# Transformer trunk with sparse attention, gated linear attention and two MLPs

A Trainium2 kernel in Tile, and a series of changes to it. Each change is traced through the code, then its result is given.

The kernel runs a 256-token, 2048-wide trunk through sparse attention, an MLP, gated linear attention and a second MLP, with the residual kept in the four `xs` tiles. Matmul operands are split into an F32R high part and a remainder, so a projection in `mode_a` issues three matmuls per 128-row step into each of two `pacc` tiles. The main code issues the projections, while much of the evacuation, normalisation and attention is in generators that `W.tick()` steps between matmuls. `Plan` keeps a modelled clock per engine and counts the slots of tags such as `aux`, `acc`, `op`, `t4`, `qT`, `p` and `pT`, and a generator resumes only when the slots it names are free. Tags without such a count, such as `junk`, `sums` and `nb0`, rely on their own or their pool's `bufs` and on the order in which the code is emitted.

## The inputs

The reference program's inputs, by name, type and shape:

~~~text
x: float32 [1, 256, 2048]
norm_mix: float32 [2, 2048]
norm_mlp: float32 [2, 2048]
mlp_w_up: float32 [2, 2048, 8192]
mlp_w_down: float32 [2, 8192, 2048]
nsa_w_in: float32 [1, 2048, 5168]
nsa_w_out: float32 [1, 2048, 2048]
nsa_q_norm: float32 [1, 128]
nsa_k_norm: float32 [1, 3, 128]
nsa_cmp_pe: float32 [1, 2, 32, 128]
nsa_cmp_w1: float32 [1, 2, 4096, 128]
nsa_cmp_w2: float32 [1, 2, 128, 128]
gla_w_in: float32 [1, 2048, 6160]
gla_w_gate_up: float32 [1, 16, 1024]
gla_b_gate: float32 [1, 1024]
gla_o_norm: float32 [1, 512]
gla_w_out: float32 [1, 2048, 2048]
swa_w_in: float32 [0, 2048, 2560]
swa_w_out: float32 [0, 2048, 2048]
swa_q_norm: float32 [0, 64]
swa_k_norm: float32 [0, 64]
swa_sinks: float32 [0, 32]
~~~

## The kernel

This version passes the check below. Parts that the changes do not touch are left out, as marked.

~~~python
import math
from contextlib import ExitStack
import numpy as np
import concourse.bass as bass
import concourse.tile as tile
from concourse import mybir
from concourse._compat import with_exitstack
F32 = mybir.dt.float32
F32R = mybir.dt.float32r
U8 = mybir.dt.uint8
AF = mybir.ActivationFunctionType
ALU = mybir.AluOpType
AX = mybir.AxisListType
P = 128
T = 256
NT = 2
D = 2048
KT = 16
NB = 4
DFF = 8192
EPS = 1e-6
NEG = -1e30
SCALE = P ** -0.5
GELU_C = math.sqrt(2.0 / math.pi)
class Plan:
    MARGIN = 250.0
    def __init__(self):
        self.t = {"pe": 0.0, "act": 0.0, "dve": 0.0, "pool": 0.0}
        self.done = {}
        self.slots = {}
        self.held = {}
        self.streams = []
    def key(self, ap):
        return ap.tensor.name
    def ready(self, *aps):
        return max([self.done.get(self.key(x), 0.0) for x in aps], default=0.0) + self.MARGIN
    def run(self, eng, cost, outs, ins):
        t = max([self.t[eng], self.t["pe"]] + [self.done.get(self.key(x), 0.0) + 60.0 for x in ins
                                               if x is not None and not isinstance(x, (int, float))])
        if eng == "pe":
            t = max([self.t["pe"]] + [self.done.get(self.key(x), 0.0) + 60.0 for x in ins])
        self.t[eng] = t + cost
        for o in outs:
            self.done[self.key(o)] = self.t[eng]
        return self.t[eng]
    def pool(self, tag, n):
        self.slots[tag] = [0.0] * n
    def can(self, needs):
        return all(sum(f <= self.t["pe"] for f in self.slots[tag]) >= n for tag, n in needs.items())
    def take(self, tag, ap):
        s = self.slots[tag]
        i = min(range(len(s)), key=lambda j: s[j])
        assert s[i] < 1e12, tag
        s[i] = 1e13
        self.held[self.key(ap)] = (tag, i)
    def give(self, ap, t=None):
        tag, i = self.held.pop(self.key(ap))
        self.slots[tag][i] = (self.t["pe"] if t is None else t) + 100.0
    def spawn(self, gen):
        s = {"gen": gen, "ready": 0.0, "need": {}, "done": False}
        self.streams.append(s)
        self._step(s)
        return s
    def _step(self, s):
        try:
            r = next(s["gen"])
            s["ready"], s["need"] = r if isinstance(r, tuple) else (r, {})
        except StopIteration:
            s["done"] = True
            self.streams.remove(s)
    def tick(self, slack=2500.0):
        taken = set()
        for s in list(self.streams):
            if max(self.t["act"], self.t["dve"]) > self.t["pe"] + slack:
                return
            if s["ready"] <= self.t["pe"]:
                if not (taken & set(s["need"])) and self.can(s["need"]):
                    self._step(s)
                else:
                    taken |= {tag for tag, n in s["need"].items() if not self.can({tag: n})}
    def drain(self, s):
        while not s["done"]:
            before = [(id(q), q["ready"], q["need"]) for q in self.streams]
            self.tick(1e9)
            if before == [(id(q), q["ready"], q["need"]) for q in self.streams]:
                self.t["pe"] += 50.0
                self.stuck = getattr(self, "stuck", 0) + 1
                assert self.stuck < 40000, [(q["gen"].__name__, q["gen"].gi_frame.f_lineno, q["ready"] - self.t["pe"], q["need"]) for q in self.streams] + [(k, v) for k, v in self.slots.items()]
    def wait(self, needs):
        while not all(sum(f < 1e12 for f in self.slots[tag]) >= n for tag, n in needs.items()):
            self.tick(1e9)
            self.t["pe"] += 50.0
            self.stuck = getattr(self, "stuck", 0) + 1
            assert self.stuck < 40000, (needs, [(q["gen"].__name__, q["gen"].gi_frame.f_lineno, q["ready"] - self.t["pe"], q["need"]) for q in self.streams] + [(k, v) for k, v in self.slots.items()])
@with_exitstack
def trunk_kernel(ctx: ExitStack, tc: tile.TileContext, a: dict, out: bass.AP):
    nc = tc.nc
    PS = bass.MemoryType.PSUM
    ctx.enter_context(tc.manual_schedule())
    W = Plan()
    uid = [0]
    def nm(s):
        uid[0] += 1
        return f"{s}_{uid[0]}"
    const = ctx.enter_context(tc.tile_pool(name="const", bufs=1))
    xpool = ctx.enter_context(tc.tile_pool(name="xpool", bufs=1))
    opool = ctx.enter_context(tc.tile_pool(name="opool", bufs=7))
    wraw = ctx.enter_context(tc.tile_pool(name="wraw", bufs=3))
    wsp = ctx.enter_context(tc.tile_pool(name="wsp", bufs=3))
    small = ctx.enter_context(tc.tile_pool(name="small", bufs=2))
    zpool = ctx.enter_context(tc.tile_pool(name="zpool", bufs=1))
    pacc = ctx.enter_context(tc.tile_pool(name="pacc", bufs=4, space=PS))
    paux = ctx.enter_context(tc.tile_pool(name="paux", bufs=4, space=PS))
    W.pool("aux", 4)
    W.pool("acc", 4)
    W.pool("op", 7)
    def free(ap):
        n = 1
        for d in ap.shape[1:]:
            n *= d
        return n
    def in_psum(ap):
        return W.key(ap).startswith("ps")
    def mm(dst, lhsT, rhs, **kw):
        n = free(rhs)
        if lhsT.dtype == F32R:
            c = n / 2.4 + 3 if n >= 128 else 107.0
        else:
            c = max(4 * n / 2.4 + 3, 214.0)
        W.run("pe", c, [dst], [lhsT, rhs])
        nc.tensor.matmul(dst, lhsT, rhs, skip_group_check=True, **kw)
    def transpose(dst, src, idn):
        W.run("pe", 56.0 if src.dtype == F32R else 110.0, [dst], [src])
        nc.tensor.transpose(dst, src, idn)
    def act(dst, src, func, bias=None, scale=None, acc=None):
        c = free(src) * 0.833 + (60 if in_psum(src) else 100)
        kw = {}
        outs = [dst]
        ins = [src]
        for k, v in (("bias", bias), ("scale", scale)):
            if v is not None:
                kw[k] = v
                if not isinstance(v, float):
                    c += 95
                    ins.append(v)
        if acc is not None:
            kw["accum_out"] = acc
            outs.append(acc)
            c += 95
        W.run("act", c, outs, ins)
        nc.scalar.activation(dst, src, func, **kw)
    def copy(dst, src):
        W.run("act", free(src) * 0.833 + (60 if in_psum(src) else 100), [dst], [src])
        nc.scalar.copy(dst, src)
    def tt(dst, x, y, op):
        W.run("dve", free(dst) * 1.042 + 75, [dst], [x, y])
        nc.vector.tensor_tensor(dst, x, y, op=op)
    def stt(dst, x, s, y, op0, op1):
        W.run("dve", free(dst) * 1.042 + 75, [dst], [x, s, y])
        nc.vector.scalar_tensor_tensor(dst, x, s, y, op0=op0, op1=op1)
    def ts(dst, x, s1, s2, op0, op1=None):
        W.run("dve", free(dst) * (1.042 if in_psum(x) else 0.53) + 100, [dst], [x, s1, s2])
        if op1 is None:
            nc.vector.tensor_scalar(dst, x, s1, None, op0=op0)
        else:
            nc.vector.tensor_scalar(dst, x, s1, s2, op0=op0, op1=op1)
    def vcopy(dst, src):
        W.run("dve", free(dst) * (1.042 if in_psum(src) else 0.53) + 75, [dst], [src])
        nc.vector.tensor_copy(dst, src)
    def reduce(dst, src, op, negate=False):
        W.run("dve", free(src) * 1.042 + 75, [dst], [src])
        nc.vector.tensor_reduce(dst, src, axis=AX.X, op=op, negate=negate)
    def recip(dst, src):
        W.run("dve", free(dst) * 8.3 + 75, [dst], [src])
        nc.vector.reciprocal(dst, src)
    def rpow(dst, src):
        W.run("pool", 2000.0, [dst], [src])
        nc.gpsimd.tensor_tensor(dst, src, mhalf[:src.shape[0], :free(src)], op=ALU.pow)
    def evac_split(hi, lo, src, scale):
        act(hi, src, AF.Copy, scale=scale)
        stt(lo, src, scale, hi.bitcast(F32), ALU.mult, ALU.subtract)
    def aux(shape, dtype=F32):
        t = paux.tile(shape, dtype, tag="aux", name=nm("psx"))
        W.take("aux", t)
        return t
    def acc():
        W.wait({"acc": 2})
        r = []
        for _ in range(NT):
            t = pacc.tile([P, 512], F32, tag="acc", name=nm("psa"))
            W.take("acc", t)
            r.append(t)
        return r
    def give(*aps):
        for x in aps:
            W.give(x, max(W.t["act"], W.t["dve"], W.t["pe"]))
    def slotted(pool, tag, n):
        W.pool(tag, n)
        def alloc(shape, dtype=F32):
            t = pool.tile(list(shape), dtype, tag=tag, name=nm(tag), bufs=n)
            W.take(tag, t)
            return t
        return alloc
    def operand():
        W.wait({"op": 1})
        t = opool.tile([P, 4, 2, T], F32R, tag="op", name=nm("op"))
        W.take("op", t)
        return t
    cid = const.tile([P, P + 4 * KT], F32, name="cid")
# ... lines 210 to 212 left out
    mhalf = const.tile([P, 8], F32, name="mhalf")
    nc.gpsimd.memset(mhalf, -0.5)
    xs = [xpool.tile([P, NT, 512], F32, name=f"xs{n}") for n in range(NB)]
    class Weights:
        AHEAD = 2
        def __init__(self, units):
            self.units = units
            self.raws = {}
            self.parts = {}
            self.loaded = 0
            self.cut = 0
            self.used = 0
        def load(self):
# ... lines 226 to 229 left out
            raw = wraw.tile([P, 2048], F32, tag="raw", name=nm("raw"))
# ... lines 231 to 239 left out
        def split(self):
# ... lines 241 to 246 left out
            if m is None:
                src = raw[:, half * 1024:(half + 1) * 1024]
                hi = wsp.tile([P, 1024], F32R, tag="wh", name=nm("wh"))
                lo = wsp.tile([P, 1024], F32R, tag="wl", name=nm("wl"))
# ... lines 251 to 253 left out
            else:
                rv = raw[:, :KT * m].rearrange("p (k m) -> p k m", m=m)[:, 8 * half:8 * half + 8, :]
                w = wsp.tile([P, 8, 2, m], F32R, tag="wh", name=nm("wh"))
# ... lines 257 to 260 left out
            if half == 1:
                del self.raws[u]
                self.load()
        def next(self):
            while self.cut <= self.used + self.AHEAD and self.cut < 2 * len(self.units):
                self.split()
            r = self.parts.pop(self.used)
            self.used += 1
            return r
    units = []
    for b in range(10):
        units += [(a["nsa_in"][b, kg], None) for kg in range(4)]
        if b == 3:
            units.append((a["nsa_gate"], 48))
    for half in range(2):
        units += [(a["nsa_out"][n, 2 * half + j], None) for n in range(NB) for j in range(2)]
    def mlp_units(layer):
        u = [(a["mlp_up"][layer, f], None) for f in range(8)]
        for c in range(8):
            if c < 7:
                u += [(a["mlp_up"][layer, 8 * (c + 1) + f], None) for f in range(8)]
            u += [(a["mlp_down"][layer, c, n, j], None) for n in range(NB) for j in range(2)]
        return u
    units += mlp_units(0)
    units.append((a["gla_lr"], 16))
    units += [(a["gla_in"][b, kg], None) for b in range(12) for kg in range(4)]
    units += [(a["gla_out"][n, kg], None) for n in range(NB) for kg in range(4)]
    units += mlp_units(1)
    weights = Weights(units)
    def mode_a(op, ps, kts, before=None):
        k0, k1 = kts[0], kts[-1]
        for i in range(0, len(kts), 2):
# ... lines 293 to 297 left out
            for t in range(NT):
                for j, kt in enumerate(pair):
                    wh = hi[:, j * 512:(j + 1) * 512]
                    wl = lo[:, j * 512:(j + 1) * 512]
                    o = op[kt // 4]
                    xh = o[:, kt % 4, 0, t * P:(t + 1) * P]
                    xl = o[:, kt % 4, 1, t * P:(t + 1) * P]
                    mm(ps[t], xh, wh, start=(kt == k0), stop=False)
                    mm(ps[t], xh, wl, start=False, stop=False)
                    mm(ps[t], xl, wh, start=False, stop=(kt == k1))
                W.tick()
    def gate_product(m, op, before=None):
        W.wait({"aux": 1})
        ps = aux([P, 512])
        for hf in range(2):
            w = weights.next()
            for k in range(8):
                kt = 8 * hf + k
                if before is not None:
                    before(kt)
                mm(ps[:2 * m, :], w[:, k, :, :].rearrange("p a m -> p (a m)"),
                   op[kt // 4][:, kt % 4, :, :].rearrange("p a b -> p (a b)"), start=(kt == 0), stop=(kt == KT - 1))
        ga = zpool.tile([P, T], F32, tag="junk", name=nm("ga"))
        copy(ga[:2 * m, :], ps[:2 * m, 0:T])
        gz = zpool.tile([P, T], F32, tag="gz", name=nm("gz"))
        tt(gz[:2 * m, :], ps[:2 * m, T:2 * T], ga[:2 * m, :], ALU.add)
        give(ps)
        W.tick()
        return gz
    def transposed(src, cols):
        pt = aux([P, 2, NT, P])
        for j, c in enumerate(cols):
            for t in range(NT):
                transpose(pt[:, j, t, :], src[:, t, c:c + P], ident)
        return pt
    class Prep:
        def __init__(self, which):
            self.which = which
            self.op = [None] * NB
            self.st = [None] * NB
            self.ss = small.tile([P, NT, NB], F32, tag="ss", name=nm("ss"))
        def start(self, n):
            self.st[n] = W.spawn(self.block(n))
        def block(self, n):
# ... lines 342 to 344 left out
            for jj in range(2):
                yield 0.0, {"aux": 1}
                pt = transposed(xs[n], [(2 * jj + j) * P for j in range(2)])
                for j in range(2):
                    k = 2 * jj + j
                    g = gains[:, self.which, 4 * n + k:4 * n + k + 1]
                    evac_split(o[:, k, 0, :], o[:, k, 1, :], pt[:, j, :, :].rearrange("p t k -> p (t k)"), g)
                give(pt)
            self.sq[n] = W.spawn(self.squares(n))
        sq = {}
        def squares(self, n):
            for t in range(NT):
                yield 0.0
                junk = zpool.tile([P, 512], F32, tag="junk", name=nm("junk"))
                act(junk, xs[n][:, t, :], AF.Square, acc=self.ss[:, t, n:n + 1])
        def before(self, kt):
            if kt % 4 == 0 and not self.st[kt // 4]["done"]:
                W.drain(self.st[kt // 4])
        def free(self):
            for o in self.op:
                W.give(o)
        def mean(self):
            for n in range(NB):
                W.drain(self.sq[n])
            ms = small.tile([P, NT], F32, tag="ms", name=nm("ms"))
            reduce(ms, self.ss, ALU.add)
            ts(ms, ms, 1.0 / D, EPS, ALU.mult, ALU.add)
            return ms
        def rstd(self):
            r = small.tile([P, NT], F32, tag="rstd", name=nm("rstd"))
            rpow(r, self.mean())
            return r
    def mlp(prep, after, last):
        op = prep.op
        with tc.tile_pool(name="mlpz", bufs=2) as zp:
            def do_up(c):
                hts = []
                for f in range(8):
                    if f % 4 == 0:
                        if c % 2:
                            ht = operand()
                        else:
                            ht = zp.tile([P, 4, 2, T], F32R, tag="ht", name=nm("ht"))
                        hts.append(ht)
                    W.wait({"aux": 1})
                    ps = aux([P, 512])
                    for half in range(2):
                        hi, lo = weights.next()
                        for j in range(8):
                            kt = 8 * half + j
                            if c == 0 and f == 0:
                                prep.before(kt)
                            o = op[kt // 4]
                            mm(ps, hi[:, j * P:(j + 1) * P], o[:, kt % 4, :, :].rearrange("p a b -> p (a b)"),
                               start=(kt == 0), stop=False)
                            mm(ps[:, T:2 * T], lo[:, j * P:(j + 1) * P], o[:, kt % 4, 0, :], start=False,
                               stop=(kt == KT - 1))
                            if j % 4 == 3:
                                W.tick()
                    zt = zp.tile([P, T], F32, tag="zt", name=nm("zt"))
                    copy(zt, ps[:, 0:T])
                    zz = zp.tile([P, T], F32, tag="zz", name=nm("zz"))
                    tt(zz, ps[:, T:2 * T], zt, ALU.add)
                    give(ps)
                    zr = zp.tile([P, T], F32, tag="zr", name=nm("zr"))
# ... lines 410 to 413 left out
            def do_down(c, hts, r2):
                for n in range(NB):
                    ps = acc()
                    mode_a(hts, ps, list(range(8)))
                    for t in range(NT):
                        stt(xs[n][:, t, :], ps[t], r2[:, t:t + 1], xs[n][:, t, :], ALU.mult, ALU.add)
                        if last and c == 7:
                            nc.sync.dma_start(out[t * P:(t + 1) * P, n * 512:(n + 1) * 512], xs[n][:, t, :])
                    give(*ps)
                    if c == 7 and after is not None:
# ... lines 424 to 428 left out
            r2 = small.tile([P, NT], F32, tag="r2", name=nm("r2"))
# ... lines 430 to 435 left out
                cur = nxt
    def nsa(prep, after):
        op = prep.op
        G, HPG = 4, 4
        with tc.tile_pool(name="nsa1", bufs=1) as s1, tc.tile_pool(name="nsa2", bufs=1) as s2:
            t4 = slotted(s2, "t4", 2)
            qtile = slotted(s2, "qT", 4)
            ptile = slotted(s2, "p", 2)
            pttile = slotted(s2, "pT", 2)
            rtile = slotted(s2, "rope", 1)
            cst = {}
            def constants():
                identr = s1.tile([P, P], F32R, name="identr")
                vcopy(identr, ident)
                maskf = t4([P, 288])
                nc.gpsimd.dma_start(maskf, a["nsa_mask"])
                maskr = s1.tile([P, 288], F32R, name="maskr")
                cs = zpool.tile([P, NT, 2, 32], F32, tag="gz", name="cs")
                nc.gpsimd.dma_start(cs, a["rope_tok"])
                csc = s1.tile([64, 2, 32], F32, name="csc")
                nc.gpsimd.dma_start(csc, a["rope_cmp"])
                gb = s1.tile([P, 4, 32], F32, name="gb")
                nc.gpsimd.dma_start(gb, a["nsa_g"][:, 0:32].partition_broadcast(P))
                gcol = s1.tile([P, 4], F32, name="gcol")
                nc.gpsimd.dma_start(gcol, a["nsa_gT"])
                nc.gpsimd.memset(gcol[0:32, :], 1.0)
                w2 = s1.tile([P, 2, P], F32, name="w2")
                nc.gpsimd.dma_start(w2, a["cmp_w2"])
                pe = s1.tile([P, 2, 32], F32, name="pe")
                nc.gpsimd.dma_start(pe, a["cmp_pe"])
                stack = s1.tile([96, 48], F32, name="stack")
                nc.gpsimd.dma_start(stack, a["gate_stack"])
                vsel = s1.tile([48, 2], F32, name="vsel")
                nc.gpsimd.dma_start(vsel, a["cmp_sel"])
                cst.update(identr=identr, maskr=maskr, gcol=gcol, w2=w2, pe=pe, stack=stack, vsel=vsel,
                           maskf=maskf, cs=cs, csc=csc, gb=gb)
            def tables():
                yield 12000.0
                cs, csc, gb = cst["cs"], cst["csc"], cst["gb"]
                vcopy(cst["maskr"], cst["maskf"])
                W.give(cst["maskf"], W.t["dve"])
                tabs = {}
                for w in (0, 2, 3):
                    tb = s1.tile([P, 2, NT, 32], F32, name=f"tab{w}")
                    def bc(lo, hi):
                        return gb[:, w, lo:hi].unsqueeze(1).to_broadcast([P, NT, hi - lo])
                    tt(tb[:, 0, :, :], cs[:, :, 0, :], bc(0, 32), ALU.mult)
# ... lines 483 to 486 left out
                tabc = s1.tile([64, 2, 32], F32, name="tabc")
# ... lines 488 to 491 left out
            def factors():
                rstd = prep.rstd()
                r2d = s1.tile([P, NT], F32, name="r2d")
                tt(r2d, rstd, rstd, ALU.mult)
                ts(r2d, r2d, 1.0 / P, None, ALU.mult)
                rhalf = s1.tile([P, NT], F32, name="rhalf")
                ts(rhalf, rstd, 0.5, None, ALU.mult)
                cst.update(rstd=rstd, r2d=r2d, rhalf=rhalf)
            kT = [s1.tile([P, 2, 528], F32R, name=f"kT{g}") for g in range(G)]
            vv = [s1.tile([P, 2, NT, 512], F32R, name=f"vv{i}") for i in range(2)]
            vC = s1.tile([48, G, P], F32R, name="vC")
            gt = s1.tile([P, NT, 48], F32, name="gt")
            def proj(before=None):
                ps = acc()
                mode_a(op, ps, list(range(KT)), before)
                return ps
            def normed(dst, ps):
                rstd, r2d = cst["rstd"], cst["r2d"]
                f = small.tile([P, NT, HPG], F32, tag="f", name=nm("f"))
# ... lines 511 to 514 left out
                for t in range(NT):
                    for h in range(HPG):
                        sq = zpool.tile([P, P], F32, tag="sq", name=nm("sq"), bufs=2)
# ... lines 518 to 522 left out
                f2 = small.tile([P, NT * HPG], F32, tag="f2", name=nm("f2"))
                rpow(f2, f.rearrange("p t h -> p (t h)"))
                yield W.ready(f2)
                fo = small.tile([P, NT, HPG], F32, tag="fo", name=nm("fo"))
# ... lines 527 to 532 left out
            def rope(tile_, tb):
# ... lines 534 to 537 left out
                def bc(w, lo, hi):
                    return tb[:, w, :, lo:hi].unsqueeze(2).to_broadcast([P, NT, nh, hi - lo])
# ... lines 540 to 542 left out
                tt(v[:, :, :, 0:32], ra, rb, ALU.add)
                W.give(rt, W.t["dve"])
            def keys(ps, g0):
                yield 0.0, {"t4": 1}
                kn = t4([P, NT, 512])
                yield from normed(kn, ps)
                for br in range(2):
# ... lines 550 to 560 left out
            def values(ps, v):
                for t in range(NT):
                    evac_split(v[:, 0, t, :], v[:, 1, t, :], ps[t], cst["rstd"][:, t:t + 1])
                    give(ps[t])
            def compress(ps, which):
                yield 0.0, {"t4": 2}
                kc = t4([P, NT, 512])
                kcT = t4([P, G, T])
                while "rstd" not in cst:
                    yield 0.0
# ... lines 571 to 573 left out
                for gg in range(2):
                    yield W.ready(kc), {"aux": 1}
                    pt = transposed(kc, [(2 * gg + j) * P for j in range(2)])
                    vcopy(kcT[:, 2 * gg:2 * gg + 2, :], pt.rearrange("p j t k -> p j (t k)"))
                    give(pt)
                W.give(kc)
                raws = []
                for u in range(2):
                    yield 0.0, {"pT": 1}
                    raw = pttile([P, 1024])
                    nc.sync.dma_start(raw, a["cmp_w1"][which, u])
                    W.done[W.key(raw)] = W.t["pe"] + 9000.0
                    raws.append(raw)
                yield 0.0, {"aux": 1}
                ph = aux([P, 512])
                for u in range(4):
                    yield W.ready(kcT), {"qT": 1}
                    blk = qtile([P, 8, G, 16])
                    nc.gpsimd.memset(blk[:, :, :, 15:16], 0.0)
                    W.run("pool", 300.0, [blk], [])
                    for g in range(G):
                        src = kcT[:, g, 8 * u:]
                        src = bass.AP(tensor=src.tensor, offset=src.offset,
                                      ap=[list(src.ap[0]), [1, 8], [16, 15]])
                        tt(blk[:, :, g, 0:15], src,
                           cst["pe"][:, which, 8 * u:8 * u + 8].unsqueeze(2).to_broadcast([P, 8, 15]), ALU.add)
                    if u == 3:
                        W.give(kcT, W.t["dve"])
                    yield W.ready(blk, raws[u])
                    for l in range(8):
                        mm(ph[:, 0:64], raws[u][:, l * P:(l + 1) * P],
                           blk[:, l, :, :].rearrange("p g c -> p (g c)"),
                           start=(u == 0 and l == 0), stop=(u == 3 and l == 7))
                        if l == 3:
                            yield 0.0
                    W.give(blk)
                    W.give(raws[u])
                    if u < 2:
                        yield 0.0, {"pT": 1}
                        raw = pttile([P, 1024])
                        nc.sync.dma_start(raw, a["cmp_w1"][which, u + 2])
                        W.done[W.key(raw)] = W.t["pe"] + 9000.0
                        raws.append(raw)
                sq = zpool.tile([P, 64], F32, tag="gl1", name=nm("gl"))
                act(sq, ph[:, 0:64], AF.Square)
                xh = zpool.tile([P, 64], F32, tag="gl2", name=nm("gl"))
                act(xh, ph[:, 0:64], AF.Copy, scale=0.5)
                W.give(ph, W.t["act"])
                yield W.ready(xh)
                ts(sq, sq, 2 * 0.044715, 2.0, ALU.mult, ALU.add)
                tt(sq, sq, xh, ALU.mult)
                yield W.ready(sq)
                th = zpool.tile([P, 64], F32, tag="gl3", name=nm("gl"))
                act(th, sq, AF.Tanh, scale=GELU_C)
                yield W.ready(th)
                ge = zpool.tile([P, 64], F32, tag="gl4", name=nm("gl"))
                stt(ge, th, 1.0, xh, ALU.add, ALU.mult)
                w2 = cst["w2"]
                if which == 0:
                    yield W.ready(ge), {"aux": 1}
                    pk = aux([P, 512])
                    mm(pk[:64, 0:P], ge, w2[:, 0, :], start=True, stop=True)
                    sqk = zpool.tile([64, P], F32, tag="sq", name=nm("sqk"), bufs=2)
                    ssk = small.tile([64, 1], F32, tag="ssk", name=nm("ssk"))
                    act(sqk, pk[:64, 0:P], AF.Square, acc=ssk)
                    kk = s1.tile([64, P], F32, name="kk")
# ... lines 640 to 643 left out
                    rk = small.tile([64, 1], F32, tag="rk", name=nm("rk"))
# ... lines 645 to 647 left out
                    ra = zpool.tile([64, 32], F32, tag="gl1", name=nm("rca"))
                    rb = zpool.tile([64, 32], F32, tag="gl2", name=nm("rcb"))
# ... lines 650 to 661 left out
                else:
                    ge3 = zpool.tile([P, G, 3, 16], F32, tag="sq", name="ge3", bufs=2)
# ... lines 664 to 666 left out
                    for g in range(G):
                        mm(pv[:48, g * P:(g + 1) * P], ge3[:, g, :, :].rearrange("p a c -> p (a c)"),
                           w2[:, 1, :], start=True, stop=True)
                    vh = ptile([48, 512], F32R)
                    copy(vh, pv[:48, :])
                    yield W.ready(vh)
                    vl = zpool.tile([48, 512], F32, tag="junk", name="vl")
                    tt(vl, pv[:48, :], vh.bitcast(F32), ALU.subtract)
                    W.give(pv, W.t["dve"])
                    ts(vl, vl, cst["vsel"][:, 1:2], None, ALU.mult)
                    stt(vC.rearrange("p g d -> p (g d)"), vh.bitcast(F32), cst["vsel"][:, 0:1], vl, ALU.mult, ALU.add)
                    W.give(vh, W.t["dve"])
            def gate():
                gz = gate_product(48, op)
                def rest():
                    yield W.ready(gz), {"aux": 1}
                    pt = aux([P, 512])
                    for t in range(NT):
                        mm(pt[:, t * 48:(t + 1) * 48], gz[:96, t * P:(t + 1) * P], cst["stack"], start=True, stop=True)
                    for t in range(NT):
                        act(gt[:, t, :], pt[:, t * 48:(t + 1) * 48], AF.Tanh, scale=cst["rhalf"][:, t:t + 1])
                    W.give(pt, W.t["act"])
                    yield W.ready(gt)
                    ts(gt, gt, 0.5, 0.5, ALU.mult, ALU.add)
                return W.spawn(rest())
            def queries(ps, g, heads):
                yield 0.0, {"t4": 1}
                qs = t4([P, NT, 512])
                yield from normed(qs, ps)
                yield 0.0, {"rope": 1}
                rope(qs, cst["tabs"][0])
                for w in first_wait:
                    while not w["done"]:
                        yield 0.0
                yield 0.0, {"op": 1}
                oT = operand()
                oTs[g] = oT
                for hh in range(2):
                    yield W.ready(qs), {"aux": 1, "qT": 2}
                    pt = transposed(qs, [(2 * hh + j) * P for j in range(2)])
                    for j in range(2):
                        qT = qtile([P, 2, T], F32R)
                        evac_split(qT[:, 0, :], qT[:, 1, :], pt[:, j, :, :].rearrange("p t k -> p (t k)"),
                                   cst["gcol"][:, 0:1])
                        heads.append(W.spawn(attend(g, 2 * hh + j, qT, oT)))
                    give(pt)
                W.give(qs)
            def attend(g, h, qT, oT):
                k = kT[g]
                maskr = cst["maskr"]
                yield W.ready(qT, k), {"aux": 3, "p": 1}
                s0, s1a, s1b = [aux([P, 512]) for _ in range(3)]
                p = ptile([P, 800])
                def score(ps, lo, n, t, mask):
                    qh = qT[:, 0, t * P:(t + 1) * P]
                    ql = qT[:, 1, t * P:(t + 1) * P]
                    kh = k[:, 0, lo:lo + n]
                    kl = k[:, 1, lo:lo + n]
                    dst = ps[:, 0:n]
                    mm(dst, qh, kh, start=True, stop=False)
                    mm(dst, qh, kl, start=False, stop=False)
                    mm(ps[:, 0:mask.shape[-1]], cst["identr"], mask, start=False, stop=False)
                    mm(dst, ql, kh, start=False, stop=True)
                score(s0, 0, 272, 0, maskr[:, 0:272])
                score(s1a, 0, 272, 1, maskr[:, 272:288])
                score(s1b, 272, 256, 1, maskr[:, 16:272])
                W.give(qT)
                mx = small.tile([P, 2, 2], F32, tag="mx", name=nm("mx"))
                nb0 = small.tile([P, 3], F32, tag="nb0", name=nm("nb0"))
                nb1 = small.tile([P, 3], F32, tag="nb1", name=nm("nb1"))
                sums = small.tile([P, 8], F32, tag="sums", name=nm("sums"))
                def largest(dst, src):
                    reduce(dst, src, ALU.max, negate=True)
                def ex(c0, src, nb_, br, i):
                    n = src.shape[-1]
                    act(p[:, c0:c0 + n], src, AF.Exp, bias=nb_[:, br:br + 1], scale=SCALE, acc=sums[:, i:i + 1])
                largest(nb0[:, 0:1], s0[:, 0:16])
                largest(nb0[:, 1:3], s0[:, 16:272].rearrange("p (b k) -> p b k", b=2))
                ts(nb0, nb0, SCALE, None, ALU.mult)
                yield W.ready(nb0)
                ex(0, s0[:, 0:16], nb0, 0, 0)
                ex(32, s0[:, 16:144], nb0, 1, 1)
                ex(160, s0[:, 144:272], nb0, 2, 2)
                W.give(s0, W.t["act"])
                largest(nb1[:, 0:1], s1a[:, 0:16])
                largest(mx[:, 0, :], s1a[:, 16:272].rearrange("p (b k) -> p b k", b=2))
                largest(mx[:, 1, :], s1b[:, 0:256].rearrange("p (b k) -> p b k", b=2))
                tt(nb1[:, 1:3], mx[:, 0, :], mx[:, 1, :], ALU.min)
                ts(nb1, nb1, SCALE, None, ALU.mult)
                yield W.ready(nb1)
                ex(16, s1a[:, 0:16], nb1, 0, 3)
                ex(288, s1a[:, 16:144], nb1, 1, 4)
                ex(416, s1a[:, 144:272], nb1, 2, 5)
                yield 0.0
                ex(544, s1b[:, 0:128], nb1, 1, 6)
                ex(672, s1b[:, 128:256], nb1, 2, 7)
                W.give(s1a, W.t["act"])
                W.give(s1b, W.t["act"])
                yield W.ready(p)
                tt(sums[:, 4:6], sums[:, 4:6], sums[:, 6:8], ALU.add)
                wg = small.tile([P, 6], F32, tag="wg", name=nm("wg"))
                recip(wg, sums[:, 0:6])
                col = g * HPG + h
                wv = wg.rearrange("p (t b) -> p t b", b=3)
                tt(wv, wv, gt[:, :, 3 * col:3 * col + 3], ALU.mult)
                pc = p[:, 0:32].rearrange("p (t c) -> p t c", t=2)
                tt(pc, pc, wv[:, :, 0:1].to_broadcast([P, 2, 16]), ALU.mult)
                pv0 = p[:, 32:288].rearrange("p (b k) -> p b k", b=2)
                tt(pv0, pv0, wg[:, 1:3].unsqueeze(2).to_broadcast([P, 2, P]), ALU.mult)
                p3 = small.tile([P, NT, 3, 16], F32R, tag="p3", name=nm("p3"), bufs=2)
                copy(p3[:, :, 0:2, :], pc.unsqueeze(2).to_broadcast([P, NT, 2, 16]))
                yield W.ready(p3)
                pv1 = p[:, 288:800].rearrange("p (c b k) -> p c b k", b=2, k=P)
                tt(pv1, pv1, wg[:, 4:6].unsqueeze(1).unsqueeze(3).to_broadcast([P, 2, 2, P]), ALU.mult)
                tt(p3[:, :, 2, :], pc, p3[:, :, 0, :].bitcast(F32), ALU.subtract)
                yield W.ready(p, p3), {"aux": 2, "pT": 1}
                pta = aux([P, 512])
                ptb = aux([P, 512])
# ... lines 785 to 790 left out
                for t in range(NT):
                    transpose(ptc[:48, t * P:(t + 1) * P], p3[:, t, :, :].rearrange("p a c -> p (a c)"),
                              cst["identr"])
                W.give(p)
                pT = pttile([P, 2, 768], F32R)
                pTc = small.tile([48, T], F32R, tag="pTc", name=nm("pTc"), bufs=2)
                copy(pT[:, 0, 0:512], pta)
                copy(pT[:, 0, 512:768], ptb[:, 0:256])
                tt(pT[:, 1, 0:512], pta, pT[:, 0, 0:512].bitcast(F32), ALU.subtract)
                W.give(pta, W.t["dve"])
                yield 0.0
                vcopy(pTc, ptb[:48, 256:512])
                tt(pT[:, 1, 512:768], ptb[:, 0:256], pT[:, 0, 512:768].bitcast(F32), ALU.subtract)
                W.give(ptb, W.t["dve"])
                yield W.ready(pT, pTc), {"aux": 1}
                po = aux([P, 512])
                v = vv[g // 2]
                for i, (br, t, lo) in enumerate(((0, 0, 0), (0, 1, 512), (1, 1, 640), (1, 0, 256))):
                    gs = slice(br * 256 + (g % 2) * P, br * 256 + (g % 2 + 1) * P)
                    n = P if t else T
                    dst = po[:, T - n:T]
                    ph_, pl_ = pT[:, 0, lo:lo + n], pT[:, 1, lo:lo + n]
                    mm(dst, v[:, 0, t, gs], ph_, start=(i == 0), stop=False)
                    mm(dst, v[:, 0, t, gs], pl_, start=False, stop=False)
                    mm(dst, v[:, 1, t, gs], ph_, start=False, stop=False)
                mm(po[:, 0:T], vC[:, g, :], pTc, start=False, stop=True)
                W.give(pT)
                copy(oT[:, h, 0, :], po[:, 0:T])
                tt(oT[:, h, 1, :], po[:, 0:T], oT[:, h, 0, :].bitcast(F32), ALU.subtract)
                W.give(po, W.t["dve"])
            oTs = [None] * G
            constants()
# ... lines 823 to 831 left out
            for i in range(2):
# ... lines 833 to 835 left out
                if i == 0:
                    first_wait.append(gate())
                for j in range(2):
                    g = 2 * i + j
                    qst.append(W.spawn(queries(proj(), g, heads[g])))
            prep.free()
            def ready(kt):
                if not qst[kt // 4]["done"]:
                    W.drain(qst[kt // 4])
                if not heads[kt // 4][kt % 4]["done"]:
                    W.drain(heads[kt // 4][kt % 4])
# ... lines 847 to 857 left out
    def wrap(fn):
        yield 0.0
        fn()
    def gla(prep, after):
        op = prep.op
        NLEV = 8
        with tc.tile_pool(name="gla1", bufs=1) as s1, tc.tile_pool(name="gla2", bufs=1) as s2:
# ... lines 865 to 868 left out
            cum = s1.tile([P, NLEV + 1, P], F32R, name="cum")
            cumf = g8([P, NLEV + 1, P])
            nc.gpsimd.dma_start(cumf, a["gla_cum"])
            lmask = s1.tile([P, 7, 64], U8, name="lmask")
            lmaskf = zpool.tile([P, 7, 64], F32, tag="junk", name="lmaskf")
            nc.gpsimd.dma_start(lmaskf, a["gla_mask"])
            onorm = s1.tile([P, 4], F32, name="onorm")
# ... lines 876 to 882 left out
            lah = s1.tile([P, NT, 1024], F32R, name="lah")
            lal = s1.tile([P, NT, 1024], F32R, name="lal")
            cst = {}
            def consts():
                yield W.ready(cumf)
                vcopy(cum, cumf)
                W.give(cumf, W.t["dve"])
            def masks():
                vcopy(lmask, lmaskf)
# ... lines 892 to 894 left out
            def factors():
                rstd = prep.rstd()
                rq = s1.tile([P, NT], F32, name="rq")
                ts(rq, rstd, 1.0 / 16.0, None, ALU.mult)
                rhalf = s1.tile([P, NT], F32, name="rhalf2")
                ts(rhalf, rstd, 0.5, None, ALU.mult)
                cst.update(rstd=rstd, rq=rq, rhalf=rhalf)
# ... lines 902 to 941 left out
            def proj():
                ps = acc()
                mode_a(op, ps, list(range(KT)))
                return ps
            def copy_scaled(ps, col):
                W.wait({"g4": 1})
                dst = g4((P, NT, 512))
                for t in range(NT):
                    act(dst[:, t, :], ps[t], AF.Copy, scale=col[:, t:t + 1])
                    W.give(ps[t], W.t["act"])
                return dst
            def planes(src, kq, side):
                for h in range(2):
                    yield W.ready(src), {"aux": 1}
                    pt = transposed(src, [(2 * h + cc) * P for cc in range(2)])
                    copy(kq[h][:, :, side, :], pt.rearrange("p c t k -> p c (t k)"))
                    W.give(pt, W.t["act"])
            def diagonals(q, k, dg, wait):
                for h in range(2):
                    yield W.ready(q, k)
                    for t in range(NT):
                        junk = zpool.tile([P, 512], F32, tag="junk", name=nm("dj"))
# ... lines 964 to 972 left out
            def attn(hd, kq, dg, wait, res):
                while not all(w["done"] for w in wait):
                    yield 0.0
                e = []
# ... lines 977 to 1007 left out
                att = s1.tile([P, 3, P], F32, name=nm("att")) if not shared else shared[0]
# ... lines 1009 to 1044 left out
            def values(ps):
                W.wait({"g4": 2})
                vh, vl = g4((P, NT, 512), F32R), g4((P, NT, 512), F32R)
                for t in range(NT):
                    evac_split(vh[:, t, :], vl[:, t, :], ps[t], cst["rstd"][:, t:t + 1])
                    give(ps[t])
                return vh, vl
# ... lines 1052 to 1060 left out
            def head_out(hd, wait, att, v, sr):
                while not wait["done"]:
                    yield 0.0
                ah = att[0]
# ... lines 1065 to 1068 left out
                ss = small.tile([P, NT], F32, tag="oss", name=nm("oss"))
                pos = []
                for t in range(NT):
# ... lines 1072 to 1078 left out
                    junk = zpool.tile([P, 512], F32, tag="junk", name=nm("junk"))
# ... lines 1080 to 1086 left out
                ro = small.tile([P, NT], F32, tag="ro", name=nm("ro"))
# ... lines 1088 to 1105 left out
            for pr in range(2):
# ... lines 1107 to 1115 left out
                dg = small.tile([P, 2, NT], F32, tag="dg", name=nm("dg"))
# ... lines 1117 to 1126 left out
            def ready(kt):
                if kt % 4 == 0 and not ost[kt // 4]["done"]:
                    W.drain(ost[kt // 4])
# ... lines 1130 to 1149 left out
def _units_a(w):
    k, n = w.shape
    return w.reshape(k // 512, 4, P, n // 512, 512).transpose(3, 0, 2, 1, 4).reshape(n // 512, k // 512, P, 2048)
def _cols_b(w):
    return w.reshape(KT, P, w.shape[1]).transpose(1, 0, 2).reshape(P, -1)
def _constants():
# ... lines 1156 to 1158 left out
    def table(pos):
        ang = (pos.astype(np.float32)[:, None] * inv[None, :]).astype(np.float32)
        co, si = np.cos(ang), np.sin(ang)
        return np.stack([np.concatenate([co, co], -1), np.concatenate([-si, si], -1)], 1).astype(np.float32)
    pos = np.arange(T)
    c["rope_tok"] = table(pos).reshape(NT, P, 2, 32).transpose(1, 0, 2, 3)
    ends = np.tile(16 * np.arange(16) + 31, 4)
# ... lines 1166 to 1169 left out
    def cmp_mask(qpos):
        ok = (16 * cc + 31 <= qpos) & (cc < 15)
        ok = ok | ((cc == 15) & (qpos < 31))
        return np.where(ok, 0.0, NEG)
# ... lines 1174 to 1242 left out
def kernel(**inputs):
# ... lines 1244 to 1248 left out
    for n, v in arrays.items():
        feeds[f"in_{n}_dram"] = v
        aps[n] = nc.dram_tensor(f"in_{n}_dram", v.shape, mybir.dt.from_np(v.dtype), kind="ExternalInput").ap()
    out = nc.dram_tensor("out_0_dram", (T, D), F32, kind="ExternalOutput").ap()
# ... lines 1253 to 1257 left out
~~~

## The check

Each version is built for the chip and then run in the instruction-level simulator with its race detector on. The run must end, and the outputs must be finite and agree with the reference within bounds. A version can fail by a data race (a PSUM bank conflict among them), a semaphore race, a deadlock, NaN or inf, wrong values, a read of memory that it has not written, or a refusal by the build. The simulator fills memory that was never written with NaN and refuses most reads of bytes that still belong to an earlier tile. Tile gives a tile its slot at its first write; tiles of one tag take their slots in the order in which the code first writes them, while other ready work may be reordered; a deadlock over slots is found when the kernel is built.

## Change 1, to the kernel above

~~~diff
--- before.py
+++ after.py
@@ -305,7 +305,7 @@
                     mm(ps[t], xh, wh, start=(kt == k0), stop=False)
                     mm(ps[t], xh, wl, start=False, stop=False)
                     mm(ps[t], xl, wh, start=False, stop=(kt == k1))
-                W.tick()
+                    W.tick()
     def gate_product(m, op, before=None):
         W.wait({"aux": 1})
         ps = aux([P, 512])
@@ -399,7 +399,7 @@
                                start=(kt == 0), stop=False)
                             mm(ps[:, T:2 * T], lo[:, j * P:(j + 1) * P], o[:, kt % 4, 0, :], start=False,
                                stop=(kt == KT - 1))
-                            if j % 4 == 3:
+                            if j % 2:
                                 W.tick()
                     zt = zp.tile([P, T], F32, tag="zt", name=nm("zt"))
                     copy(zt, ps[:, 0:T])
@@ -599,9 +599,9 @@
                            cst["pe"][:, which, 8 * u:8 * u + 8].unsqueeze(2).to_broadcast([P, 8, 15]), ALU.add)
                     if u == 3:
                         W.give(kcT, W.t["dve"])
-                    yield W.ready(blk, raws[u])
+                    yield W.ready(blk, raw)
                     for l in range(8):
-                        mm(ph[:, 0:64], raws[u][:, l * P:(l + 1) * P],
+                        mm(ph[:, 0:64], raw[:, l * P:(l + 1) * P],
                            blk[:, l, :, :].rearrange("p g c -> p (g c)"),
                            start=(u == 0 and l == 0), stop=(u == 3 and l == 7))
                         if l == 3:
@@ -714,8 +714,8 @@
             def attend(g, h, qT, oT):
                 k = kT[g]
                 maskr = cst["maskr"]
-                yield W.ready(qT, k), {"aux": 3, "p": 1}
-                s0, s1a, s1b = [aux([P, 512]) for _ in range(3)]
+                yield W.ready(qT, k), {"aux": 1, "p": 1}
+                s0 = aux([P, 512])
                 p = ptile([P, 800])
                 def score(ps, lo, n, t, mask):
                     qh = qT[:, 0, t * P:(t + 1) * P]
@@ -728,9 +728,6 @@
                     mm(ps[:, 0:mask.shape[-1]], cst["identr"], mask, start=False, stop=False)
                     mm(dst, ql, kh, start=False, stop=True)
                 score(s0, 0, 272, 0, maskr[:, 0:272])
-                score(s1a, 0, 272, 1, maskr[:, 272:288])
-                score(s1b, 272, 256, 1, maskr[:, 16:272])
-                W.give(qT)
                 mx = small.tile([P, 2, 2], F32, tag="mx", name=nm("mx"))
                 nb0 = small.tile([P, 3], F32, tag="nb0", name=nm("nb0"))
                 nb1 = small.tile([P, 3], F32, tag="nb1", name=nm("nb1"))
@@ -748,6 +745,11 @@
                 ex(32, s0[:, 16:144], nb0, 1, 1)
                 ex(160, s0[:, 144:272], nb0, 2, 2)
                 W.give(s0, W.t["act"])
+                yield 0.0, {"aux": 2}
+                s1a, s1b = aux([P, 512]), aux([P, 512])
+                score(s1a, 0, 272, 1, maskr[:, 272:288])
+                score(s1b, 272, 256, 1, maskr[:, 16:272])
+                W.give(qT)
                 largest(nb1[:, 0:1], s1a[:, 0:16])
                 largest(mx[:, 0, :], s1a[:, 16:272].rearrange("p (b k) -> p b k", b=2))
                 largest(mx[:, 1, :], s1b[:, 0:256].rearrange("p (b k) -> p b k", b=2))
~~~

The change ticks streams more often in `mode_a` and `do_up`, makes `compress` read `raw` in place of `raws[u]`, and lets `attend` score the second query tile after releasing `s0`. Two things are to be checked: whether `raw` at each `u` is the tile loaded from `cmp_w1[which, u]` and still held, and whether `qT` stays held until the `s1a` and `s1b` scores are issued.

Before the main loop, `for u in range(2):` loads `a["cmp_w1"][which, u]` for 0 and 1, and leaves `raw` naming the tile of weights 1. Inside `for u in range(4):` a new `raw` is made only under `if u < 2:`, after that trip's matmuls, from index `u + 2`. The matmuls therefore read weights 1 at u = 0, weights 2 at u = 1, weights 3 at u = 2 and weights 3 at u = 3.

`blk` is still cut from `kcT` and `cst["pe"]` at `8 * u`. Three of the four trips multiply their block by another block's weights, and weights 0 are never read. Each tile so read is given back by `W.give(raws[u])` only in the trip of its own index, so it is loaded and held. `ph` is finite and wrong, and the `else` branch carries it into `vC`, which every `attend` reads.

`W.give(qT)` now follows `score(s1a, ...)` and `score(s1b, ...)`, and the yield for two `aux` comes before both. `qT` stays held; the wrong weights alone spoil the output.

Verdict: it gives wrong values.

Result: the version gave wrong values.

~~~text
output 0 (1, 256, 2048): relative error 5.278e-01 (under 2e-2 is asked for); farthest at (0, 72, 1137): -5.336570739746094 for 3.126232624053955
~~~

## Change 2, to the kernel above

This one passes the check and is taken as given; a later change starts from it.

~~~diff
--- before.py
+++ after.py
@@ -305,7 +305,7 @@
                     mm(ps[t], xh, wh, start=(kt == k0), stop=False)
                     mm(ps[t], xh, wl, start=False, stop=False)
                     mm(ps[t], xl, wh, start=False, stop=(kt == k1))
-                W.tick()
+                    W.tick()
     def gate_product(m, op, before=None):
         W.wait({"aux": 1})
         ps = aux([P, 512])
~~~

## Change 3, on top of change 2

~~~diff
--- before.py
+++ after.py
@@ -399,7 +399,7 @@
                                start=(kt == 0), stop=False)
                             mm(ps[:, T:2 * T], lo[:, j * P:(j + 1) * P], o[:, kt % 4, 0, :], start=False,
                                stop=(kt == KT - 1))
-                            if j % 4 == 3:
+                            if j % 2:
                                 W.tick()
                     zt = zp.tile([P, T], F32, tag="zt", name=nm("zt"))
                     copy(zt, ps[:, 0:T])
@@ -714,8 +714,8 @@
             def attend(g, h, qT, oT):
                 k = kT[g]
                 maskr = cst["maskr"]
-                yield W.ready(qT, k), {"aux": 3, "p": 1}
-                s0, s1a, s1b = [aux([P, 512]) for _ in range(3)]
+                yield W.ready(qT, k), {"aux": 1, "p": 1}
+                s0 = aux([P, 512])
                 p = ptile([P, 800])
                 def score(ps, lo, n, t, mask):
                     qh = qT[:, 0, t * P:(t + 1) * P]
@@ -728,9 +728,6 @@
                     mm(ps[:, 0:mask.shape[-1]], cst["identr"], mask, start=False, stop=False)
                     mm(dst, ql, kh, start=False, stop=True)
                 score(s0, 0, 272, 0, maskr[:, 0:272])
-                score(s1a, 0, 272, 1, maskr[:, 272:288])
-                score(s1b, 272, 256, 1, maskr[:, 16:272])
-                W.give(qT)
                 mx = small.tile([P, 2, 2], F32, tag="mx", name=nm("mx"))
                 nb0 = small.tile([P, 3], F32, tag="nb0", name=nm("nb0"))
                 nb1 = small.tile([P, 3], F32, tag="nb1", name=nm("nb1"))
@@ -748,6 +745,11 @@
                 ex(32, s0[:, 16:144], nb0, 1, 1)
                 ex(160, s0[:, 144:272], nb0, 2, 2)
                 W.give(s0, W.t["act"])
+                yield 0.0, {"aux": 2}
+                s1a, s1b = aux([P, 512]), aux([P, 512])
+                score(s1a, 0, 272, 1, maskr[:, 272:288])
+                score(s1b, 272, 256, 1, maskr[:, 16:272])
+                W.give(qT)
                 largest(nb1[:, 0:1], s1a[:, 0:16])
                 largest(mx[:, 0, :], s1a[:, 16:272].rearrange("p (b k) -> p b k", b=2))
                 largest(mx[:, 1, :], s1b[:, 0:256].rearrange("p (b k) -> p b k", b=2))
@@ -773,7 +775,7 @@
                 tt(pc, pc, wv[:, :, 0:1].to_broadcast([P, 2, 16]), ALU.mult)
                 pv0 = p[:, 32:288].rearrange("p (b k) -> p b k", b=2)
                 tt(pv0, pv0, wg[:, 1:3].unsqueeze(2).to_broadcast([P, 2, P]), ALU.mult)
-                p3 = small.tile([P, NT, 3, 16], F32R, tag="p3", name=nm("p3"), bufs=2)
+                p3 = small.tile([P, NT, 3, 16], F32R, tag="p3", name=nm("p3"))
                 copy(p3[:, :, 0:2, :], pc.unsqueeze(2).to_broadcast([P, NT, 2, 16]))
                 yield W.ready(p3)
                 pv1 = p[:, 288:800].rearrange("p (c b k) -> p c b k", b=2, k=P)
~~~

The change ticks more often in `do_up`, makes `attend` allocate and score `s1a` and `s1b` after releasing `s0`, and drops the explicit `bufs=2` from `p3`. Two things are to be checked: whether `p3` still has a slot for every `attend` that holds one, and whether streams waiting for `aux` while holding `p` and `qT` can always proceed.

`small` is opened with `bufs=2`, so `p3` without its own count still has two slots. Its first write is `copy(p3[:, :, 0:2, :], ...)` and its last readers are the transposes just above `W.give(p)`. Each `attend` takes `p` before that, and `slotted(s2, "p", 2)` admits two. At most two `p3` are live, and a third is written after an earlier one's last read.

`aux` has four slots. An `attend` now takes one for `s0`, passes only `yield W.ready(nb0)`, and gives it back before `yield 0.0, {"aux": 2}`. It holds no `aux` while waiting there, nor while waiting for `pta` and `ptb`, nor for `po`. The `aux` tiles it does hold cross only yields that ask for time.

In `compress`, `ph` stays held during waits for `qT` and `pT`, but `kcT` then occupies one of two `t4` slots and a second `compress` asks for both. One such `ph` leaves three `aux`, enough for a demand of two. `do_up` keeps one `ps` across its extra ticks, which never block.

Verdict: it passes the check.

Result: the version passed the check.

## Change 4, on top of change 3

~~~diff
--- before.py
+++ after.py
@@ -439,9 +439,9 @@
         G, HPG = 4, 4
         with tc.tile_pool(name="nsa1", bufs=1) as s1, tc.tile_pool(name="nsa2", bufs=1) as s2:
             t4 = slotted(s2, "t4", 2)
-            qtile = slotted(s2, "qT", 4)
-            ptile = slotted(s2, "p", 2)
-            pttile = slotted(s2, "pT", 2)
+            qtile = slotted(s2, "qT", 5)
+            ptile = slotted(s2, "p", 3)
+            pttile = slotted(s2, "pT", 1)
             rtile = slotted(s2, "rope", 1)
             cst = {}
             def constants():
@@ -577,16 +577,13 @@
                     vcopy(kcT[:, 2 * gg:2 * gg + 2, :], pt.rearrange("p j t k -> p j (t k)"))
                     give(pt)
                 W.give(kc)
-                raws = []
-                for u in range(2):
+                yield 0.0, {"aux": 1}
+                ph = aux([P, 512])
+                for u in range(4):
                     yield 0.0, {"pT": 1}
                     raw = pttile([P, 1024])
                     nc.sync.dma_start(raw, a["cmp_w1"][which, u])
-                    W.done[W.key(raw)] = W.t["pe"] + 9000.0
-                    raws.append(raw)
-                yield 0.0, {"aux": 1}
-                ph = aux([P, 512])
-                for u in range(4):
+                    W.done[W.key(raw)] = W.t["pe"] + 7000.0
                     yield W.ready(kcT), {"qT": 1}
                     blk = qtile([P, 8, G, 16])
                     nc.gpsimd.memset(blk[:, :, :, 15:16], 0.0)
@@ -599,21 +596,15 @@
                            cst["pe"][:, which, 8 * u:8 * u + 8].unsqueeze(2).to_broadcast([P, 8, 15]), ALU.add)
                     if u == 3:
                         W.give(kcT, W.t["dve"])
-                    yield W.ready(blk, raws[u])
+                    yield W.ready(blk, raw)
                     for l in range(8):
-                        mm(ph[:, 0:64], raws[u][:, l * P:(l + 1) * P],
+                        mm(ph[:, 0:64], raw[:, l * P:(l + 1) * P],
                            blk[:, l, :, :].rearrange("p g c -> p (g c)"),
                            start=(u == 0 and l == 0), stop=(u == 3 and l == 7))
                         if l == 3:
                             yield 0.0
                     W.give(blk)
-                    W.give(raws[u])
-                    if u < 2:
-                        yield 0.0, {"pT": 1}
-                        raw = pttile([P, 1024])
-                        nc.sync.dma_start(raw, a["cmp_w1"][which, u + 2])
-                        W.done[W.key(raw)] = W.t["pe"] + 9000.0
-                        raws.append(raw)
+                    W.give(raw)
                 sq = zpool.tile([P, 64], F32, tag="gl1", name=nm("gl"))
                 act(sq, ph[:, 0:64], AF.Square)
                 xh = zpool.tile([P, 64], F32, tag="gl2", name=nm("gl"))
@@ -775,7 +766,7 @@
                 tt(pc, pc, wv[:, :, 0:1].to_broadcast([P, 2, 16]), ALU.mult)
                 pv0 = p[:, 32:288].rearrange("p (b k) -> p b k", b=2)
                 tt(pv0, pv0, wg[:, 1:3].unsqueeze(2).to_broadcast([P, 2, P]), ALU.mult)
-                p3 = small.tile([P, NT, 3, 16], F32R, tag="p3", name=nm("p3"))
+                p3 = small.tile([P, NT, 3, 16], F32R, tag="p3", name=nm("p3"), bufs=2)
                 copy(p3[:, :, 0:2, :], pc.unsqueeze(2).to_broadcast([P, NT, 2, 16]))
                 yield W.ready(p3)
                 pv1 = p[:, 288:800].rearrange("p (c b k) -> p c b k", b=2, k=P)
~~~

The change resizes `qT` to five slots, `p` to three and `pT` to one, loads `compress` weights one at a time, and writes `bufs=2` on `p3`. Two things are to be checked: whether `compress` and `attend` always progress with a single `pT` slot, and whether the two-slot `small` tags such as `nb0`, `nb1` and `sums` cover every `attend` that `p` admits at once.

In `compress` each trip takes one `pT`, loads index `u` into `raw`, reads that same `raw` and ends with `W.give(raw)`. In `attend` the holder of `pT` waits only for one `aux` for `po`. No holder asks for a second `pT`, and the weights match their block.

`slotted(s2, "p", 3)` admits three attends, A, B and C; five `qT` let `queries` spawn a second pair while the first holds two. `sums` has `bufs=2`. It is first written by `ex(0, s0[:, 0:16], nb0, 0, 0)` and last read by `recip`. Three `s0` leave one `aux` free until the planner's PE clock passes their release times, so A and B stop at `{"aux": 2}`, while C's first `ex` needs only `W.ready(nb0)`. C's `ex` is emitted ahead of the second-half exponentials of A and B.

ScalarE's queue is strict FIFO on the Trainium skill's PSUM page. C's `ex` waits for a `sums` slot; A and B free theirs after `recip`, which needs `ex(672, ...)`, queued behind C's. `nb0` escapes, because first-half exponentials free it. C's `s0` keeps its bank, so matmuls and weight loads stall too: deadlock.

Verdict: it deadlocks.

Result: the version deadlocked.

~~~text
DeadlockException: Deadlock detected!
Tile raw_273_1525 (needed by I-1526, InstDMACopy from kernel.py::235) is waiting for a slot of tag 'raw' of pool 'wraw' (bufs=3); all of that tag's slots are held by raw_228_1323, raw_234_1361, raw_242_1406.
Tile sums_266_1477 (needed by I-1497, InstActivation from kernel.py::151) is waiting for a slot of tag 'sums' of pool 'small' (bufs=2); all of that tag's slots are held by sums_254_1448, sums_260_1461.
Tile psx_275_1531 (needed by I-1536, InstMatmult from kernel.py::131) is waiting for a slot of tag 'aux' of pool 'paux' (bufs=4); all of that tag's slots are held by psx_261_1468, psx_269_1506, psx_270_1507, psx_274_1530.
If the tiles on a line above must be live at the same time, raise bufs= for their tag or give some of them another tag.
  line 1246, in kernel: with tile.TileContext(nc) as tc:
~~~

## Change 5, to the kernel above

~~~diff
--- before.py
+++ after.py
@@ -447,7 +447,7 @@
             def constants():
                 identr = s1.tile([P, P], F32R, name="identr")
                 vcopy(identr, ident)
-                maskf = t4([P, 288])
+                maskf = zpool.tile([P, 288], F32, tag="junk", name="maskf")
                 nc.gpsimd.dma_start(maskf, a["nsa_mask"])
                 maskr = s1.tile([P, 288], F32R, name="maskr")
                 cs = zpool.tile([P, NT, 2, 32], F32, tag="gz", name="cs")
@@ -473,7 +473,6 @@
                 yield 12000.0
                 cs, csc, gb = cst["cs"], cst["csc"], cst["gb"]
                 vcopy(cst["maskr"], cst["maskf"])
-                W.give(cst["maskf"], W.t["dve"])
                 tabs = {}
                 for w in (0, 2, 3):
                     tb = s1.tile([P, 2, NT, 32], F32, name=f"tab{w}")
~~~

The change allocates `maskf` from `zpool` under the tag `junk` instead of through `t4`, and removes its `W.give` in `tables`. Two things are to be checked: whether the copy of `maskf` into `maskr` can run before any later `junk` tile needs that slot, and whether the planner's `t4` takes and gives still match the tiles that actually use `t4` slots.

`zpool` has `bufs=1`, so `junk` is one slot. `constants()` fills it with the load of `maskf`, whose only reader is `vcopy(cst["maskr"], cst["maskf"])` in `tables`, behind `yield 12000.0`. `squares` takes a `junk` tile behind `yield 0.0` and needs no counted slot. Block 0 costs eight transposes, 8 x 110 = 880 ns on the planner's clock, so its Square is emitted well before the copy.

The later blocks wait for later `xs` loads, so their `evac_split` calls follow that Square. Block 1's precede 12,000 ns. On the Trainium skill's PSUM page both queues are strict FIFO. ScalarE stops at the Square until `maskf` is released; the releasing `vcopy` stands on VectorE behind an `stt` that reads `hi`; that `hi` comes from an `act` behind the Square. The circle is closed, and weight tiles waiting on these engines are not released either.

For `t4`, the take and the `W.give` disappear together, so the planner's count still matches. The `junk` slot alone deadlocks the build.

Verdict: it deadlocks.

Result: the version deadlocked.

~~~text
DeadlockException: Deadlock detected!
Tile junk_21_186 (needed by I-187, InstActivation from kernel.py::151) is waiting for a slot of tag 'junk' of pool 'zpool' (bufs=1); all of that tag's slots are held by maskf_124.
Tile raw_26_209 (needed by I-210, InstDMACopy from kernel.py::235) is waiting for a slot of tag 'raw' of pool 'wraw' (bufs=3); all of that tag's slots are held by raw_14_154, raw_6_101, raw_7_105.
If the tiles on a line above must be live at the same time, raise bufs= for their tag or give some of them another tag.
  line 1252, in kernel: with tile.TileContext(nc) as tc:
~~~
